# A change to a kernel

A Trainium2 kernel in Tile for eight cores. Each change is traced through the code before it is run; then its result is given, and at the end why.

## The inputs

From the reference program:

~~~python
D_MODEL = 1024
BATCH = 1
SEQ = 512
DEPTH = 1
DEC_BATCH = 1
DEC_SEQ = 1024
PAST_LEN = 128
HEAD_DIM = 64
N_HEADS = D_MODEL // HEAD_DIM
A_HEADS = N_HEADS // 2
A_KV_HEADS = 2
A_GROUP = A_HEADS // A_KV_HEADS
A_RADIUS = 128
B_HEADS = N_HEADS - A_HEADS
B_DILATIONS = ((128, 1), (512, 4), (2048, 16))
A_WIDTH = A_HEADS * HEAD_DIM
A_KV_WIDTH = A_KV_HEADS * HEAD_DIM
B_WIDTH = B_HEADS * HEAD_DIM
MIX_WIDTH = A_WIDTH + B_WIDTH
IN_WIDTH = A_WIDTH + 2 * A_KV_WIDTH + 3 * B_WIDTH
N_EXPERTS = 16
N_GROUPS = 4
EXPERTS_PER_GROUP = N_EXPERTS // N_GROUPS
TOP_K = 2
D_EXPERT = 256
D_SHARED = 256
DEEPNORM_ALPHA = (2 * DEPTH) ** 0.25
DEEPNORM_BETA = (8 * DEPTH) ** -0.25
LN_EPS = 1e-5
RMS_EPS = 1e-6
kernel_name = "hybrid_bidir_window_dilated_moe_encoder"
_drawn_inputs = setup_float32
def setup_float32(seed: int = 0) -> dict:
    key = jax.random.key(0)
    ks = jax.random.split(key, 22)
    nrm = jax.random.normal
    f32 = jnp.float32
    col_scale = jnp.concatenate([
        jnp.ones((A_WIDTH + A_KV_WIDTH,), f32),
        jnp.full((A_KV_WIDTH,), DEEPNORM_BETA, f32),
        jnp.ones((2 * B_WIDTH,), f32),
        jnp.full((B_WIDTH,), DEEPNORM_BETA, f32)])
    return {
        "x_prompt": nrm(ks[0], (BATCH, SEQ, D_MODEL), f32),
        "x_sample": nrm(ks[1], (DEC_BATCH, DEC_SEQ, D_MODEL), f32),
        "w_in": nrm(ks[2], (DEPTH, D_MODEL, IN_WIDTH), f32) * D_MODEL ** -0.5 * col_scale,
        "sink_a": nrm(ks[3], (DEPTH, A_HEADS), f32),
        "norm_a": 1.0 + 0.02 * nrm(ks[4], (DEPTH, A_WIDTH), f32),
        "norm_b": 1.0 + 0.02 * nrm(ks[5], (DEPTH, B_WIDTH), f32),
        "w_out": nrm(ks[6], (DEPTH, MIX_WIDTH, D_MODEL), f32) * MIX_WIDTH ** -0.5 * DEEPNORM_BETA,
        "ln1_g": 1.0 + 0.02 * nrm(ks[7], (DEPTH, D_MODEL), f32),
        "ln1_b": 0.02 * nrm(ks[8], (DEPTH, D_MODEL), f32),
        "w_router": nrm(ks[9], (D_MODEL, N_EXPERTS), f32) * D_MODEL ** -0.5,
        "router_bias": 0.01 * nrm(ks[10], (N_EXPERTS,), f32),
        "w_gate": nrm(ks[11], (DEPTH, N_EXPERTS, D_MODEL, D_EXPERT), f32) * D_MODEL ** -0.5,
        "w_up": nrm(ks[12], (DEPTH, N_EXPERTS, D_MODEL, D_EXPERT), f32) * D_MODEL ** -0.5,
        "w_down": nrm(ks[13], (DEPTH, N_EXPERTS, D_EXPERT, D_MODEL), f32) * D_EXPERT ** -0.5 * DEEPNORM_BETA,
        "ws_gate": nrm(ks[14], (DEPTH, D_MODEL, D_SHARED), f32) * D_MODEL ** -0.5,
        "ws_up": nrm(ks[15], (DEPTH, D_MODEL, D_SHARED), f32) * D_MODEL ** -0.5,
        "ws_down": nrm(ks[16], (DEPTH, D_SHARED, D_MODEL), f32) * D_SHARED ** -0.5 * DEEPNORM_BETA,
        "ln2_g": 1.0 + 0.02 * nrm(ks[17], (DEPTH, D_MODEL), f32),
        "ln2_b": 0.02 * nrm(ks[18], (DEPTH, D_MODEL), f32),
    }
def setup_float32(seed=0):
    import zlib
    import numpy as np
    out = dict(_drawn_inputs(seed))
    spreads = {}
    factors = {}
    for name, (base, spread) in spreads.items():
        noise = np.random.default_rng([zlib.crc32(name.encode()), seed]).standard_normal(out[name].shape)
        drawn = base * np.exp(spread * noise) if base else spread * noise
        out[name] = __import__('jax').numpy.asarray(drawn.astype(out[name].dtype))
    for name, factor in factors.items():
        out[name] = (out[name] * factor).astype(out[name].dtype)
    return out
def setup_inputs():
    return {k: jnp.asarray(v).astype(jnp.bfloat16) for k, v in setup_float32(0).items()}
~~~

## The kernel

This version passes the check below. Parts that the changes do not touch are left out, as marked.

~~~python
import contextlib
import ml_dtypes
import numpy as np
import concourse.bass as bass
from concourse import mybir
from concourse.replica_groups import get_cc_xor_peer_info
BF = mybir.dt.bfloat16
F32 = mybir.dt.float32
OP = mybir.AluOpType
AF = mybir.ActivationFunctionType
AX = mybir.AxisListType
ALL = ("core_a", "core_b", "hbm")
CAP = 48
# ... lines 14 to 68 left out
def strided(T, base, d, r, i0, n):
    return T[:, base + d * i0: base + d * (i0 + n)].rearrange("p (i r) -> p r i", r=d)[:, r, :]
def kernel(tc, ins, outs):
    nc = tc.nc
    pid = nc.partition_id()
    V, A, P, T = nc.vector, nc.scalar, nc.gpsimd, nc.tensor
# ... lines 75 to 79 left out
    def attention_true_max(cp, mixT, qT, kv, vk, V1, sink, ident):
        with tc.psum_pool(name="tmp", bufs=2) as pp, tc.sbuf_pool(name="tms", bufs=2, side="right") as sb:
            dist = sb.tile([128, 1920], F32, name="dist", bufs=1)
            nc.sync.dma_start(out=dist[:], in_=ds_d[0])
            slope = sb.tile([128, 2], F32, name="slope", bufs=1)
            nc.sync.dma_start(out=slope[:], in_=sl_d[bass.ds(pid, 1), :].partition_broadcast(128).rearrange("p a b -> p (a b)"))
            sinkf = sb.tile([128, 1], F32, name="sinkf", bufs=1)
            V.tensor_copy(out=sinkf[:], in_=sink[:])
            for hd in range(2):
                part = slice(64 * hd, 64 * hd + 64)
                keys = kv if hd == 0 else vk
                vals = slice(0, 64) if hd == 0 else slice(128, 192)
                bias = sb.tile([128, 1920], F32, name="bias", bufs=1)
                nc.sync.dma_start(out=bias[:], in_=ds_d[1 + hd])
                V.scalar_tensor_tensor(out=bias[:], in0=dist[:], scalar=slope[:, hd:hd + 1], in1=bias[:], op0=OP.mult, op1=OP.add)
                for seq in range(2):
                    base, L = 512 * seq, 512 * (seq + 1)
                    for qb in range(L // 128):
                        sm = sb.tile([128, 1024], F32, name="sm")
                        for c in range(0, L, 512):
                            ps = pp.tile([128, 512], F32, name="ps")
                            T.matmul(ps[:], qT[part, base + qb * 128:base + qb * 128 + 128], keys[part, base + c:base + c + 512], start=True, stop=True)
                            x = 896 - 128 * qb + c
                            V.scalar_tensor_tensor(out=sm[:, c:c + 512], in0=ps[:], scalar=0.125, in1=bias[:, x:x + 512], op0=OP.mult, op1=OP.add)
# ... lines 104 to 107 left out
                        V.tensor_scalar(out=st[:, 1:2], in0=st[:, 0:1], scalar1=-1.0, scalar2=None, op0=OP.mult)
                        A.activation(out=sm[:, 0:L], in_=sm[:, 0:L], func=AF.Exp, bias=st[:, 1:2], accum_out=st[:, 2:3])
                        if hd == 0:
                            A.activation(out=st[:, 3:4], in_=sinkf[:], func=AF.Exp, bias=st[:, 1:2])
                            V.tensor_tensor(out=st[:, 2:3], in0=st[:, 2:3], in1=st[:, 3:4], op=OP.add)
                        V.reciprocal(out=st[:, 2:3], in_=st[:, 2:3])
                        pn = sb.tile([128, 1024], BF, name="pn")
                        V.tensor_scalar(out=pn[:, 0:L], in0=sm[:, 0:L], scalar1=st[:, 2:3], scalar2=None, op0=OP.mult)
                        pt = pp.tile([128, 8, 128], BF, name="pt")
                        pT = sb.tile([128, 8, 128], BF, name="pT")
                        for k in range(L // 128):
                            T.transpose(pt[:, k], pn[:, k * 128:k * 128 + 128], ident)
                        V.tensor_copy(out=pT[:, 0:L // 128], in_=pt[:, 0:L // 128])
                        po = pp.tile([128, 128], F32, name="po")
                        for k in range(L // 128):
                            T.matmul(po[part], V1[:, base // 128 + k, vals], pT[:, k], start=(k == 0), stop=(k == L // 128 - 1))
                        j0 = 128 + 16 * qb if seq == 0 else 16 * qb
                        V.tensor_copy(out=mixT[part, :, j0:j0 + 16], in_=po[part].rearrange("p (j s) -> p s j", s=8))
    def body(slow, bad):
        A.preload_act_table_set("natural_log_exp_and_others")
        with tc.sbuf_pool(name="const", bufs=1) as cp:
            att_stack = contextlib.ExitStack()
            ap = att_stack.enter_context(tc.sbuf_pool(name="att", bufs=1, side="right"))
# ... lines 131 to 133 left out
            def wcols(c0):
                return w_in[0, :, bass.ds(c0, 64)].rearrange("(t p) c -> p t c", p=128)
# ... lines 136 to 143 left out
            hm = ap.tile([128, 1408], BF, name="hm")
            nc.sync.dma_start(out=cb[:], in_=cb_d[:, :])
            sink = cp.tile([128, 1], BF, name="sink")
# ... lines 147 to 154 left out
            nc.scalar.dma_start(out=sink[:], in_=ins["sink_a"][:, bass.ds(pid, 1)].partition_broadcast(128).rearrange("p a b -> p (a b)"))
            nc.sync.dma_start_transpose(out=xT[:, :, 512:1024], in_=xs[0, 0:512, :])
            nc.sync.dma_start(out=hm[:], in_=hm_d[bass.ds(pid, 1), :, :].rearrange("o p c -> (o p) c"))
            nc.sync.dma_start_transpose(out=xT[:, :, 1024:1536], in_=xs[0, 512:1024, :])
            g1T = cp.tile([128, 2, 8], BF, name="g1T")
            nc.sync.dma_start(out=g1T[:, 0], in_=ins["ln1_g"][0, :].rearrange("(t p) -> p t", p=128), allow_slow_non_contiguous=True)
            nc.sync.dma_start(out=g1T[:, 1], in_=ins["ln1_b"][0, :].rearrange("(t p) -> p t", p=128), allow_slow_non_contiguous=True)
            wr = cp.tile([128, 8, 16], BF, name="wr")
            nc.sync.dma_start(out=wr[:], in_=ins["w_router"][:, :].rearrange("(t p) e -> p t e", p=128))
            w_out = ins["w_out"]
            wor = cp.tile([128, 1024], BF, name="wor")
            nc.sync.dma_start(out=wor[0:64], in_=w_out[0, bass.ds(pid * 64, 64), :])
            nc.sync.dma_start(out=wor[64:128], in_=w_out[0, bass.ds(pid * 64 + 512, 64), :])
            ident = cb[:, 0:128]
# ... lines 169 to 177 left out
            nc.sync.dma_start(out=nrm[64:128, :], in_=ins["norm_b"][0, :].rearrange("(r p) -> p r", p=64), allow_slow_non_contiguous=True)
            rb = cp.tile([128, 16], BF, name="rb")
            nc.sync.dma_start(out=rb[:], in_=ins["router_bias"][:].partition_broadcast(128))
            held = []
            wo = cp.tile([128, 8, 1024], BF, name="wo")
            held.append(lambda: nc.sync.dma_start(out=wo[0:64], in_=w_out[0, 0:512, :].rearrange("(r p) c -> p r c", p=64)))
            held.append(lambda: nc.sync.dma_start(out=wo[64:128], in_=w_out[0, 512:1024, :].rearrange("(r p) c -> p r c", p=64)))
            wsg = cp.tile([128, 8, 256], BF, name="wsg")
            wsu = cp.tile([128, 8, 256], BF, name="wsu")
            wsgn = cp.tile([128, 8, 256], BF, name="wsgn")
            wsun = cp.tile([128, 8, 256], BF, name="wsun")
            held.append(lambda: nc.sync.dma_start(out=wsg[:], in_=ins["ws_gate"][0].rearrange("(t p) f -> p t f", p=128)))
            held.append(lambda: nc.sync.dma_start(out=wsu[:], in_=ins["ws_up"][0].rearrange("(t p) f -> p t f", p=128)))
            lnp = cp.tile([128, 4, 1024], BF, name="lnp")
            for i, nm in enumerate(["ln1_g", "ln1_b", "ln2_g", "ln2_b"]):
                held.append(lambda i=i, nm=nm: nc.sync.dma_start(out=lnp[:, i, :], in_=ins[nm][0, :].partition_broadcast(128)))
            lnq = cp.tile([128, 4, 512], BF, name="lnq")
            for i, nm in enumerate(["ln1_g", "ln1_b", "ln2_g", "ln2_b"]):
                for k in range(2):
                    held.append(lambda i=i, nm=nm, k=k: nc.sync.dma_start(out=lnq[64 * k:64 * k + 64, i, :], in_=ins[nm][0, 512 * k:512 * k + 512].partition_broadcast(64)))
            wsd = cp.tile([128, 2, 1024], BF, name="wsd")
            held.append(lambda: nc.sync.dma_start(out=wsd[:], in_=ins["ws_down"][0].rearrange("(t p) f -> p t f", p=128)))
            wg = cp.tile([128, 2, 8, 256], BF, name="wg")
            wu = cp.tile([128, 2, 8, 256], BF, name="wu")
# ... lines 202 to 208 stand in the diff
            ones = cp.tile([128, 512], BF, name="ones")
            V.memset(ones[:], 1.0)
            lzero = cp.tile([128, 128], BF, name="lzero")
# ... lines 212 to 219 stand in the diff
            g1f = cp.tile([128, 2, 8], F32, name="g1f")
            gal = cp.tile([128, 8], F32, name="gal")
            mixT = cp.tile([128, 8, 192], BF, name="mixT")
            mx = cp.tile([128, 8, 192], BF, name="mx")
            cs = cp.tile([128, 2, 16], F32, name="cs")
            wl = cp.tile([128, 2, 16], BF, name="wl")
            wlr = cp.tile([128, 8, 32], BF, name="wlr")
            wlr2 = cp.tile([128, 8, 32], BF, name="wlr2")
            def a2a(dst, src, pat, kind="rearrange"):
                with tc.collective(replica_groups=GROUPS, shared_outs=[dst], sems=1, **STREAM[slow]) as cc:
                    (recv,) = cc.sems
                    inc = cc.remote_dma_broadcast_einops(dst, src, remote_sem=recv, **{kind: pat})
                    cc.wait_inc(recv, inc, acquire=[dst])
            def a2a_pieces(steps, dst, pat):
                with tc.collective(replica_groups=GROUPS, shared_outs=dst, sems=len(steps), **STREAM[slow]) as cc:
                    sent = []
                    for recv, step in zip(cc.sems, steps):
                        to, src = step()
                        sent.append((recv, cc.remote_dma_broadcast_einops(to, src, remote_sem=recv, rearrange=pat), to))
                    for recv, inc, to in sent:
                        cc.wait_inc(recv, inc, acquire=[to])
            def gather(cc, recv, dst, src, stores):
                for arm in tc.SwitchCoreId([mybir.EngineType.Pool, mybir.EngineType.SP], n=256):
# ... lines 243 to 255 left out
            def transposes(dst, full, packed, ti):
                if ti == 0:
                    for t in range(8):
                        T.transpose(dst[:, t], full[:, t * 128:t * 128 + 128], ident)
                    return [(slice(4 * k, 4 * k + 4), dst[:, 4 * k:4 * k + 4]) for k in range(2)]
                for t in range(4):
                    T.transpose(dst[:, 2 * t:2 * t + 2].rearrange("p a n -> p (a n)"), packed[:, t * 128:t * 128 + 128], ident)
                return [(slice(4 * k, 4 * k + 4), dst[:].rearrange("p (t k) n -> p k t n", k=2)[:, k]) for k in range(2)]
            last_pv = []
            def keep_warm(pool, n, tag, after):
                w = pool.tile([128, 512], F32, name="warm", tag=tag)
                with tc.issue_after(after.ins):
                    for _ in range(n):
                        T.matmul(w[:], lzero[:], ones[:], start=True, stop=True)
            def hold(dma, ins):
                tc.add_manual_dep(dma.ins, ins.ins.name, mybir.DependencyInfo(mybir.DependencyClass.Sync, mybir.DependencyReason.DATA), reason="after the exchange")
            qT = ap.tile([128, 1536], BF, name="qT")
            vk = ap.tile([128, 1536], BF, name="vk")
            kv = ap.tile([128, 1536], BF, name="kv")
            kvs = ap.tile([128, 8, 192], BF, name="kvs")
            kvr = ap.tile([128, 8, 192], BF, name="kvr")
            V1 = ap.tile([128, 12, 192], BF, name="V1")
            V4 = ap.tile([128, 12, 128], BF, name="V4")
            P.memset(V1[:], 1.0)
            P.memset(V4[:], 1.0)
            lo_, hi_ = slice(0, 64), slice(64, 128)
            guard = cp.tile([128, 40], F32, name="guard")
            P.memset(guard[:], 0.0)
            slots = iter(range(39))
            def watch(rows):
                i = next(slots)
                return guard[rows, i:i + 1]
            def pin(op):
                return tc.keep_in_program_order(op)
            def mm(*args, **kw):
                return pin(T.matmul(*args, skip_group_check=True, **kw))
            attn = contextlib.ExitStack()
            accp = attn.enter_context(tc.psum_pool(name="accp", bufs=1))
            ep = attn.enter_context(tc.sbuf_pool(name="ep", bufs=4))
            pj = None
            def project(ch, g):
                c = slice(ch * 512, ch * 512 + 512)
                ps = pj.tile([128, 512], F32, name="proj", tag="pj")
                for t in range(8):
                    mm(ps[:], w2[:, t, g * 128:(g + 1) * 128], xT[:, t, c], start=(t == 0), stop=(t == 7))
                if g == 1:
                    pin(A.copy(out=vk[:, c], in_=ps[:]))
                else:
                    pin(V.tensor_copy(out=qT[:, c], in_=ps[:]))
            def key4(M, seq):
                if seq == 0:
                    return [strided(M, 0, 4, r, 0, 128) for r in range(4)]
                return [strided(M, 512, 4, r, kb * 128, 128) for r in range(4) for kb in range(2)]
            def tiles_of(M, lo, hi):
                return [M[:, i * 128:i * 128 + 128] for i in range(lo, hi)]
            def vtrans(dst, tiles, part):
                pst = pj.tile([128, 8, 64], BF, name="vtr", tag="pj")
                for i in range(len(tiles)):
                    pin(T.transpose(pst[:, i], tiles[i][part], ident[part, part]))
                pin(V.tensor_copy(out=dst, in_=pst[:, 0:len(tiles)]))
            def new_acc(init, tag):
                a = accp.tile([128, 512], F32, name="acc" + tag, tag=tag)
                mm(a[:], init[:], ones[:], start=True, stop=False)
                return a
            def pv(accs, lhsT, parr, q0, n):
                q = q0
                while q < q0 + n:
                    e = min(q0 + n, (q // 512 + 1) * 512)
                    last_pv[:] = [mm(accs[q // 512][:, q % 512:q % 512 + e - q], lhsT, parr[:, q - q0:e - q0], start=False, stop=False)]
                    q = e
            def finish(a, j0, c0, c1, num, den):
                n = c1 - c0
                den_sb = ep.tile([128, 1024], F32, name="den_sb", bufs=2)
                pin(A.activation(out=den_sb[num, 0:n], in_=a[den, c0:c1], func=AF.Ln))
                pin(A.activation(out=den_sb[num, 0:n], in_=den_sb[num, 0:n], func=AF.Exp, scale=-1.0, accum_out=watch(num)))
                pin(V.tensor_tensor(out=mixT[num, :, j0:j0 + n // 8], in0=a[num, c0:c1].rearrange("p (j s) -> p s j", s=8),
                                    in1=den_sb[num, 0:n].rearrange("p (j s) -> p s j", s=8), op=OP.mult))
            def softmax_part(s, a, b, masks):
                e = ep.tile([128, 1024], BF, name="e")
                p = ep.tile([128, 1024], BF, name="p")
                pin(A.activation(out=e[:, a:b], in_=s[:, a:b], func=AF.Exp, scale=0.125, accum_out=watch(slice(0, 128))))
                for c0, c1, m in masks:
                    pin(V.tensor_tensor(out=p[:, c0:c1], in0=e[:, c0:c1], in1=m, op=OP.mult))
                return p
            def band_b(sp, seq, kb0, n):
                base, L = 512 * seq, 512 * (seq + 1)
                s = sp.tile([128, 256 * n], F32, name="s")
                info = []
                for u in range(n):
                    kb = kb0 + u
                    lo, hi = max(0, kb * 128 - 64), min(L, kb * 128 + 192)
                    off = u * 256 + lo - (kb * 128 - 64)
                    info.append((kb, lo, hi, off))
                    mm(s[:, off:off + hi - lo], vk[hi_, base + kb * 128:base + kb * 128 + 128], qT[hi_, base + lo:base + hi], start=True, stop=True)
                a, b = info[0][3], info[-1][3] + info[-1][2] - info[-1][1]
                p = softmax_part(s, a, b, [(c, min(c - c % 512 + 512, b), hm[:, 384 + c % 512:384 + min(512, b - c + c % 512)]) for c in ([a] if b <= 512 else [a, 512])])
                def values(accs):
                    for kb, lo, hi, off in info:
                        pv(accs, V1[:, base // 128 + kb, 64:192], p[:, off:off + hi - lo], lo, hi - lo)
                return values
            def dilated_b(sp, seq, r0):
                k4 = key4(vk, seq)
                if seq == 0:
                    s = sp.tile([128, 512], F32, name="s")
                    for r in range(4):
                        mm(s[:, r * 128:r * 128 + 128], k4[r][hi_], strided(qT, 0, 4, r, 0, 128)[hi_], start=True, stop=True)
                    p = softmax_part(s, 0, 512, [(128 * r, 128 * r + 128, hm[:, 896:1024]) for r in range(4)])
                    def values(accs):
                        for r in range(4):
                            mm(strided(accs[0], 0, 4, r, 0, 128), V4[:, r, :], p[:, 128 * r:128 * r + 128], start=False, stop=False)
                    return values
                s = sp.tile([128, 1024], F32, name="s")
                for i in range(2):
                    for kb in range(2):
                        c = 512 * i + 256 * kb
                        mm(s[:, c:c + 256], k4[(r0 + i) * 2 + kb][hi_], strided(qT, 512, 4, r0 + i, 0, 256)[hi_], start=True, stop=True)
                p = softmax_part(s, 0, 1024, [(512 * i, 512 * i + 512, hm[:, 896:1408]) for i in range(2)])
                def values(accs):
                    for i in range(2):
                        for kb in range(2):
                            for bk in range(2):
# ... lines 377 to 399 stand in the diff
                        mm(w[:], lzero[:], ones[:], start=True, stop=True)
                warm(6)
                for ti, n in TOK:
                    pst = pj.tile([128, 8, n], BF, name="xot", tag="pj")
                    (t0, p0), (t1, p1) = transposes(pst, x0, x0p, ti)
                    V.tensor_copy(out=xoT[:, t0, ti * 128:ti * 128 + n], in_=p0)
                    A.copy(out=xoT[:, t1, ti * 128:ti * 128 + n], in_=p1)
                for g in range(2):
                    ps = pj.tile([128, 192], F32, name="kvp", tag="pj")
                    for t in range(8):
                        for k in range(2):
                            mm(ps[64 * k:64 * k + 64], wkv[:, t, 128 * k + 64 * g:128 * k + 64 * g + 64], xoT[:, t], start=(t == 0), stop=(t == 7))
                    src = ps[:].unsqueeze(1).to_broadcast([128, 4, 192])
                    if g == 0:
                        V.tensor_copy(out=kvs[:, 0:4], in_=src)
                    else:
                        A.copy(out=kvs[:, 4:8], in_=src)
                for i in range(3):
                    P.tensor_copy(out=kvr[:, 0, i:i + 1], in_=xT[:, 7, 512 * i + 511:512 * i + 512])
                a2a(kvr[:], kvs[:], "R p S t -> S p R t")
                got_kv = P.tensor_copy(out=kv[:, 0:512].rearrange("p (j c) -> p j c", c=8), in_=kvr[:, :, 128:192].rearrange("p c j -> p j c"))
                P.tensor_copy(out=kv[:, 512:1536].rearrange("p (j c) -> p j c", c=8), in_=kvr[:, :, 0:128].rearrange("p c j -> p j c"))
                for load in held[:2]:
# ... lines 423 to 432 stand in the diff
                warm(3)
                project(0, 1)
                project(0, 0)
                vtrans(V4[:, 0:4, 64:128], key4(vk, 0), lo_)
                vtrans(V1[:, 0:4, 128:192], tiles_of(vk, 0, 4), lo_)
                if not slow:
                    accs = [new_acc(lzero, "a")]
                    todo = [band_b(sp, 0, 0, 2), band_b(sp, 0, 2, 2)]
                project(1, 1)
                if not slow:
                    todo.append(dilated_b(sp, 0, 0))
                    todo[0](accs)
                    todo[1](accs)
                project(1, 0)
                if not slow:
# ... lines 448 to 513 stand in the diff
            att_stack.close()
            gsum = cp.tile([128, 2], F32, name="gsum")
            V.tensor_reduce(out=gsum[:, 0:1], in_=guard[:], axis=AX.X, op=OP.add)
            V.tensor_scalar(out=gsum[:, 1:2], in0=gsum[:, 0:1], scalar1=1e13, scalar2=None, op0=OP.is_lt)
            a2a(mx[:], mixT[:], "R p S t -> S p R t")
            with tc.sbuf_pool(name="moe", bufs=1) as mp:
                zn0 = mp.tile([128, 1024], BF, name="zn0")
                zn1 = mp.tile([128, 512], BF, name="zn1")
                x1b = mp.tile([128, 1024], BF, name="x1b")
                x1p = mp.tile([128, 512], BF, name="x1p")
                x1T = mp.tile([128, 8, 192], BF, name="x1T")
                sc = mp.tile([128, 2, 16], F32, name="sc")
                def halves_of(z, ti):
                    return [z[:, 0], z[:, 1]] if ti == 0 else [z[:]]
                def moments(parts, mv, st=None):
                    done = st is not None
                    if not done:
                        st = mp.tile([128, 2, 6], F32, name="st", bufs=2)
                    for h, part in enumerate(parts):
                        if h or not done:
                            V.bn_stats(out=st[:, h], in_=part)
                    if len(parts) == 1:
                        P.tensor_copy(out=st[0:64, 1], in_=st[64:128, 0])
                        V.tensor_copy(out=st[64:128, 1], in_=st[0:64, 0])
                    V.bn_aggr(out=mv, in_=st[:])
                def rsqrt_of(mv, rs, nm):
                    A.activation(out=rs, in_=mv[:, :, 1], func=AF.Ln, bias=eps[:, 1:2])
                    A.activation(out=rs, in_=rs, func=AF.Exp, scale=-0.5)
                    V.scalar_tensor_tensor(out=nm, in0=mv[:, :, 0], scalar=-1.0, in1=rs, op0=OP.mult, op1=OP.mult)
                def weigh(zn, prm, g, b, out, hs_, eng):
                    eng.tensor_tensor(out=out[:, hs_], in0=zn[:, hs_], in1=prm[:, g, hs_], op=OP.mult)
                    eng.tensor_tensor(out=out[:, hs_], in0=out[:, hs_], in1=prm[:, b, hs_], op=OP.add)
                def layer_norm2(parts, out, st=None):
                    mv = mp.tile([128, 1, 2], F32, name="mv", bufs=2)
                    rs = mp.tile([128, 2], F32, name="rs", bufs=2)
                    zn = mp.tile([128, 1024], BF, name="zn", bufs=2)
                    moments(parts, mv[:, 0], st)
                    rsqrt_of(mv, rs[:, 0:1], rs[:, 1:2])
                    for h, part in enumerate(parts):
                        hs_ = slice(h * 512, h * 512 + 512)
                        A.activation(out=zn[:, hs_], in_=part, func=AF.Identity, scale=rs[:, 0:1], bias=rs[:, 1:2])
                        weigh(zn, lnp if len(parts) == 2 else lnq, 2, 3, out, hs_, V)
                        yield hs_
                def both_halves(z, lhsT, rhs0, rhs1, start, stop):
                    T.matmul(z[0:64], lhsT, rhs0, start=start, stop=stop, skip_group_check=True)
                    return T.matmul(z[64:128], lhsT, rhs1, start=start, stop=stop, skip_group_check=True)
# ... lines 560 to 566 left out
                S = mp.tile([128, 2, 2, 8, CAP], BF, name="S")
# ... lines 568 to 570 left out
                if slow:
                    zacc = [mp.tile([128, 512], F32, name="zacc%d" % i) for i in range(3)]
                def build_s(e, rd):
                    for ti in range(2):
                        V.tensor_tensor(
                            out=S[:, e, ti], in0=iota1[:, rd * CAP:rd * CAP + CAP].unsqueeze(1).to_broadcast([128, 8, CAP]),
                            in1=pm1[:, ti].rearrange("p (s e) -> p s e", e=2)[:, :, e:e + 1].to_broadcast([128, 8, CAP]), op=OP.is_equal)
                silus = []
                def swiglu(out, pg, pu, shape):
                    t = mp.tile([128] + shape, BF, name="sw%d" % shape[-1], bufs=2)
                    silus.append(A.activation(out=t[:], in_=pg, func=AF.Silu))
                    V.tensor_tensor(out=out, in0=t[:], in1=pu, op=OP.mult)
# ... lines 583 to 588 left out
                def shared_weights(pool, last):
                    P.tensor_tensor(out=wsgn[:], in0=wsg[:], in1=g1f[:, 0].unsqueeze(2).to_broadcast([128, 8, 256]), op=OP.mult)
                    P.tensor_tensor(out=wsun[:], in0=wsu[:], in1=gal[:].unsqueeze(2).to_broadcast([128, 8, 256]), op=OP.mult)
                    pb = pool.tile([128, 2, 2], F32, name="pb", tag="z1")
                    with after(last):
                        for k, w in enumerate((wsg, wsu)):
                            for ft in range(2):
                                for t in range(8):
                                    T.matmul(pb[:, k, ft:ft + 1], w[:, t, ft * 128:ft * 128 + 128], g1T[:, 1, t:t + 1], start=(t == 0), stop=(t == 7))
                    return pb
                sbias = mp.tile([128, 2, 2], F32, name="sbias")
                def shared_transposes(pool):
                    for ti, n in TOK:
                        xtp = pool.tile([128, 8, n], BF, name="xtp", tag="z%d" % ti)
                        for t, part in transposes(xtp, zn0, zn1, ti):
                            last = A.copy(out=x1T[:, t, ti * 128:ti * 128 + n], in_=part)
                    with after(last):
                        A.preload_act_table_set("silu_and_others")
                def shared_expert(pool, ft):
                    pgu = pool.tile([128, 2, 192], F32, name="pgu", tag=("z2", "z0")[ft])
                    for k, w in enumerate((wsgn, wsun)):
                        for t in range(8):
                            T.matmul(pgu[:, k], w[:, t, ft * 128:ft * 128 + 128], x1T[:, t], start=(t == 0), stop=(t == 7))
                    return pgu
                def shared_gate(pgu, ft):
                    sw = mp.tile([128, 192], BF, name="sw", bufs=2)
                    A.activation(out=sw[:], in_=pgu[:, 0], func=AF.Silu, bias=sbias[:, 0, ft:ft + 1])
                    V.scalar_tensor_tensor(out=hs[:, ft], in0=pgu[:, 1], scalar=sbias[:, 1, ft:ft + 1], in1=sw[:], op0=OP.add, op1=OP.mult)
                shared_pool = contextlib.ExitStack()
                shp = shared_pool.enter_context(tc.psum_pool(name="shp", bufs=1))
                with tc.psum_pool(name="zp", bufs=1) as zp:
# ... lines 620 to 622 left out
                    first = V.tensor_tensor(out=sq[:, 0:5], in0=mx[:, 0:5], in1=mx[:, 0:5], op=OP.mult)
                    for e in range(2):
                        for w, src, pat in ((wg, "w_gate", "(t p) f -> p t f"), (wu, "w_up", "(t p) f -> p t f"), (wd, "w_down", "(t p) f -> p t f")):
                            hold(nc.sync.dma_start(out=w[:, e], in_=ins[src][0, e].rearrange(pat, p=128)), first)
                    A.activation(out=sq[:, 5:8], in_=mx[:, 5:8], func=AF.Square)
                    for h in range(2):
                        T.matmul(zps[0][:, h], ident, x0[:, h * 512:h * 512 + 512], start=True, stop=False, skip_group_check=True)
                    T.matmul(zps[1][:], ident, x0p[:], start=True, stop=False, skip_group_check=True)
                    T.matmul(lgt[:].rearrange("p t k e -> p (t k e)"), lzero[:], ones[:, 0:64], start=True, stop=False, skip_group_check=True)
                    for t in range(8):
                        T.matmul(lg[0], xoT[:, t, 0:128], rw[:, :, t], start=False, stop=False, skip_group_check=True)
                        both_halves(lg[1], xoT[:, t, 128:192], rw[:, :, t], rw[:, :, t], False, False)
                    ms = zp.tile([128, 512], F32, name="ms", tag="ms")
                    for r in range(8):
                        last_ms = T.matmul(ms[:, 0:192], bd, sq[:, r], start=(r == 0), stop=(r == 7))
                    A.activation(out=rstd[:], in_=ms[:, 0:192], func=AF.Ln, bias=eps[:, 0:1])
                    A.activation(out=rstd[:], in_=rstd[:], func=AF.Exp, scale=-0.5)
                    for r in range(8):
                        V.scalar_tensor_tensor(out=mxn[:, r], in0=mx[:, r], scalar=nrmf[:, r:r + 1], in1=rstd[:], op0=OP.mult, op1=OP.mult)
                    keep_warm(shp, 5, "z0", last_ms)
                    for r in range(8):
                        l = mxn[:, r, 0:128]
                        for h in range(2):
                            T.matmul(zps[0][:, h], l, wo[:, r, h * 512:h * 512 + 512], start=False, stop=(r == 7), skip_group_check=True)
                        T.matmul(lg[0], l, wlr2[:, r], start=False, stop=(r == 7), skip_group_check=True)
                    for r in range(8):
                        l = mxn[:, r, 128:192]
                        both_halves(zps[1], l, wo[:, r, 0:512], wo[:, r, 512:1024], False, r == 7)
                        last_z = both_halves(lg[1], l, wlr2[:, r], wlr2[:, r], False, r == 7)
                    keep_warm(shp, 12, "z0", last_z)
# ... lines 653 to 659 left out
                    V.tensor_reduce(out=l1[:], in_=lgt[:].rearrange("p t k e -> p t e k"), axis=AX.X, op=OP.add)
# ... lines 661 to 696 left out
                    cmpg, eqg, _ = rank_parts(gs[:], 2, "g", V)
# ... lines 698 to 846 left out
                                py = yp.tile([128, 512], F32, name="py")
# ... lines 848 to 886 left out
~~~

## The check

Each version is built for the chip and then run in the instruction-level simulator with its race detector on. The run must end, and the outputs must be finite and agree with the reference within bounds. A version can fail by a data race, a semaphore race, a deadlock, NaN or inf, wrong values, a read of memory that it has not written, or a refusal by the build. The simulator fills memory that was never written with NaN and refuses most reads of bytes that still belong to an earlier tile. Tile gives a tile its slot at its first write; tiles of one tag take their slots in the order in which the code first writes them, while other ready work may be reordered; a deadlock over slots is found when the kernel is built. The race detector takes semaphore waits and drains, with what follows from them, as order. Queue order serves between TensorE's matmuls and transposes, except in the row-tile case below; on another engine it does not order a compute instruction's write after an earlier compute instruction's read, whatever the distance. It also counts as data races, when nothing orders them, two engines on one PSUM bank and 32-partition quadrant, reads included; two matmuls from different row tiles of one tiling mode into one bank and quadrant; and two Pool instructions in which different Q7 cores both read or both write the same 16 partitions, the cores being counted from each operand's start partition. A wait on an engine's compute instruction covers its earlier compute instructions. Most reads of SBUF or PSUM bytes last written under another tensor's name are refused, padding included.

## Change 1, to the kernel above

~~~diff
--- before.py
+++ after.py
@@ -202,7 +202,6 @@
             wd = cp.tile([128, 2, 2, 1024], BF, name="wd")
             nrmf = cp.tile([128, 8], F32, name="nrmf")
             esink = cp.tile([128, 1], F32, name="esink")
-            A.activation(out=esink[:], in_=sink[:], func=AF.Exp)
             eps = cp.tile([128, 2], F32, name="eps")
             P.memset(eps[:, 1:2], 1e-5 / ALPHA ** 2)
             P.memset(eps[:, 0:1], 1e-6)
@@ -212,8 +211,6 @@
             V.memset(lzero[:], 0.0)
             lsink = cp.tile([128, 128], BF, name="lsink")
             V.memset(lsink[:], 0.0)
-            V.tensor_copy(out=lsink[0:1, 64:128], in_=esink[0:1, :].to_broadcast([1, 64]))
-            V.tensor_tensor(out=lsink[32:33, 64:128], in0=esink[32:33, :].to_broadcast([1, 64]), in1=lsink[0:1, 64:128], op=OP.subtract)
             rw32 = cp.tile([128, 2, 8, 16], F32, name="rw32")
             rwu = cp.tile([128, 2, 2, 8, 16], BF, name="rwu")
             rw = cp.tile([128, 2, 8, 16], BF, name="rw")
@@ -377,23 +374,49 @@
                                 c = 512 * i + 256 * kb + 128 * bk
                                 mm(strided(accs[bk], 0, 4, r0 + i, 0, 128), V4[:, 4 + (r0 + i) * 2 + kb, :], p[:, c:c + 128], start=False, stop=False)
                 return values
-            def band_a(sp, seq, kb0):
+            def band_a(sp, seq, kb0, n):
                 base, nkb = 512 * seq, 4 * (seq + 1)
-                s = sp.tile([128, 1024], F32, name="s")
+                s = sp.tile([128, 512 * n], F32, name="s")
                 info = []
-                for u in range(2):
+                for u in range(n):
                     kb = kb0 + u
                     lo, hi = max(0, kb - 1) * 128, min(nkb, kb + 2) * 128
                     off = 128 + 384 * u + lo - (kb - 1) * 128
                     info.append((kb, lo, hi, off))
                     mm(s[:, off:off + hi - lo], kv[lo_, base + kb * 128:base + kb * 128 + 128], qT[lo_, base + lo:base + hi], start=True, stop=True)
-                a, b = info[0][3], info[1][3] + info[1][2] - info[1][1]
-                p = softmax_part(s, a, b, [(a, 512, hm[:, a - 128:384]), (512, b, hm[:, 0:b - 512])])
+                a, b = info[0][3], info[-1][3] + info[-1][2] - info[-1][1]
+                p = softmax_part(s, a, b, [(a, min(b, 512), hm[:, a - 128:min(b, 512) - 128])] + ([(512, b, hm[:, 0:b - 512])] if n == 2 else []))
                 def values(accs):
                     for kb, lo, hi, off in info:
                         pv(accs, V1[:, base // 128 + kb, 0:128], p[:, off:off + hi - lo], lo, hi - lo)
                 return values
-            with tc.psum_pool(name="pj", bufs=3) as pj, tc.psum_pool(name="sp", bufs=2) as sp:
+            woT = ap.tile([128, 8, 128], BF, name="woT")
+            def router_wo():
+                pst = pj.tile([128, 8, 128], BF, name="wot", tag="pj")
+                for t in range(8):
+                    pin(T.transpose(pst[:, t], wor[:, t * 128:t * 128 + 128], ident))
+                pin(V.tensor_copy(out=woT[:], in_=pst[:]))
+            def router_sums():
+                pc = pj.tile([128, 2, 16], F32, name="pc", tag="pj")
+                for t in range(8):
+                    for k in range(2):
+                        mm(pc[:], ones[:, 0:128], rwu[:, k, :, t], start=(t + k == 0), stop=(t + k == 8))
+                pin(V.tensor_copy(out=cs[:], in_=pc[:]))
+                pin(V.scalar_tensor_tensor(out=rw32[:, 0], in0=cs[:, 0].unsqueeze(1).to_broadcast([128, 8, 16]), scalar=-1.0 / 1024, in1=rw32[:, 0], op0=OP.mult, op1=OP.add))
+                pin(V.tensor_copy(out=rw[:, 0], in_=rw32[:, 0]))
+                pin(V.tensor_tensor(out=rw[:, 1], in0=rw32[:, 0], in1=rw[:, 0], op=OP.subtract))
+            def router_rows():
+                pw = pj.tile([128, 16], F32, name="pw", tag="pj")
+                for t in range(8):
+                    for k in range(2):
+                        mm(pw[:], woT[:, t], rw[:, k, t], start=(t + k == 0), stop=(t + k == 8))
+                pin(V.tensor_copy(out=wl[:, 0], in_=pw[:]))
+                pin(V.tensor_tensor(out=wl[:, 1], in0=pw[:], in1=wl[:, 0], op=OP.subtract))
+                a2a(wlr[:], wl[:].rearrange("p a e -> p (a e)"), "R p c -> S p R c", "repeat")
+                arrived = P.tensor_copy(out=wlr2[:], in_=wlr[:])
+                for load in held[2:]:
+                    hold(load(), arrived)
+            with tc.psum_pool(name="pj", bufs=2) as pj, tc.psum_pool(name="sp", bufs=2) as sp:
                 def warm(n):
                     w = pj.tile([128, 512], F32, name="warm", tag="pj")
                     for _ in range(n):
@@ -423,10 +446,6 @@
                     hold(load(), got_kv)
                 with tc.issue_after(got_kv.ins):
                     P.tensor_scalar(out=nrmf[:], in0=nrm[:], scalar1=1.0 / ALPHA, scalar2=None, op0=OP.mult)
-                    for i in range(2):
-                        P.tensor_tensor(out=rw32[:, i], in0=wr[:], in1=g1T[:, i].unsqueeze(2).to_broadcast([128, 8, 16]), op=OP.mult)
-                    P.tensor_copy(out=rwu[:, 0], in_=rw32[:])
-                    P.tensor_tensor(out=rwu[:, 1], in0=rw32[:], in1=rwu[:, 0], op=OP.subtract)
                     P.tensor_copy(out=g1f[:], in_=g1T[:])
                     P.tensor_scalar(out=gal[:], in0=g1f[:, 0], scalar1=1.0 / ALPHA, scalar2=None, op0=OP.mult)
                     P.tensor_copy(out=guard[:, 39:40], in_=esink[:])
@@ -448,66 +467,60 @@
                     todo[2](accs)
                     finish(accs[0], 128, 0, 512, hi_, lo_)
                 vtrans(V1[:, 4:8, 128:192], tiles_of(vk, 4, 8), lo_)
+                pin(A.activation(out=esink[:], in_=sink[:], func=AF.Exp))
+                pin(V.tensor_copy(out=lsink[0:1, 64:128], in_=esink[0:1, :].to_broadcast([1, 64])))
+                pin(V.tensor_tensor(out=lsink[32:33, 64:128], in0=esink[32:33, :].to_broadcast([1, 64]), in1=lsink[0:1, 64:128], op=OP.subtract))
+                for i in range(2):
+                    pin(V.tensor_tensor(out=rw32[:, i], in0=wr[:], in1=g1T[:, i].unsqueeze(2).to_broadcast([128, 8, 16]), op=OP.mult))
+                pin(V.tensor_copy(out=rwu[:, 0], in_=rw32[:]))
+                pin(V.tensor_tensor(out=rwu[:, 1], in0=rw32[:], in1=rwu[:, 0], op=OP.subtract))
+                router_wo()
                 project(2, 1)
+                router_sums()
+                vtrans(V1[:, 0:4, 0:64], tiles_of(kv, 0, 4), hi_)
+                if not slow:
+                    todo = [band_a(sp, 0, 0, 1), band_a(sp, 0, 1, 1)]
+                    acc_a = [new_acc(lsink, "a")]
                 project(2, 0)
+                if not slow:
+                    todo[0](acc_a)
+                    todo.append(band_a(sp, 0, 2, 1))
+                    todo[1](acc_a)
+                    todo.append(band_a(sp, 0, 3, 1))
+                router_rows()
                 vtrans(V1[:, 8:12, 128:192], tiles_of(vk, 8, 12), lo_)
                 vtrans(V4[:, 4:12, 64:128], key4(vk, 1), lo_)
-            woT = ap.tile([128, 8, 128], BF, name="woT")
-            def router_wo():
-                pst = pj.tile([128, 8, 128], BF, name="wot", tag="pj")
-                for t in range(8):
-                    pin(T.transpose(pst[:, t], wor[:, t * 128:t * 128 + 128], ident))
-                pin(V.tensor_copy(out=woT[:], in_=pst[:]))
-            def router_sums():
-                pc = pj.tile([128, 2, 16], F32, name="pc", tag="pj")
-                for t in range(8):
-                    for k in range(2):
-                        mm(pc[:], ones[:, 0:128], rwu[:, k, :, t], start=(t + k == 0), stop=(t + k == 8))
-                V.tensor_copy(out=cs[:], in_=pc[:])
-                V.scalar_tensor_tensor(out=rw32[:, 0], in0=cs[:, 0].unsqueeze(1).to_broadcast([128, 8, 16]), scalar=-1.0 / 1024, in1=rw32[:, 0], op0=OP.mult, op1=OP.add)
-                V.tensor_copy(out=rw[:, 0], in_=rw32[:, 0])
-                V.tensor_tensor(out=rw[:, 1], in0=rw32[:, 0], in1=rw[:, 0], op=OP.subtract)
-            def router_rows():
-                pw = pj.tile([128, 16], F32, name="pw", tag="pj")
-                for t in range(8):
-                    for k in range(2):
-                        mm(pw[:], woT[:, t], rw[:, k, t], start=(t + k == 0), stop=(t + k == 8))
-                V.tensor_copy(out=wl[:, 0], in_=pw[:])
-                V.tensor_tensor(out=wl[:, 1], in0=pw[:], in1=wl[:, 0], op=OP.subtract)
-                a2a(wlr[:], wl[:].rearrange("p a e -> p (a e)"), "R p c -> S p R c", "repeat")
-                arrived = P.tensor_copy(out=wlr2[:], in_=wlr[:])
-                for load in held[2:]:
-                    hold(load(), arrived)
-            with tc.psum_pool(name="pj1", bufs=1) as pj, tc.psum_pool(name="sp2", bufs=2) as sp:
-                beside = {1: lambda: router_wo(), 2: lambda: vtrans(V1[:, 0:4, 0:64], tiles_of(kv, 0, 4), hi_),
-                          3: lambda: vtrans(V1[:, 4:12, 0:64], tiles_of(kv, 4, 12), hi_), 5: lambda: router_sums(), 7: lambda: router_rows()}
-                accs = {}
-                def accumulators(key):
-                    if key not in accs:
-                        accs[key] = [new_acc(lzero if key == "b1" else lsink, tag) for tag in (["a"] if key == "a0" else ["b0", "b1"])]
-                    return accs[key]
-                units = [("b1", lambda: band_b(sp, 1, 0, 4), []), ("b1", lambda: band_b(sp, 1, 4, 4), []),
-                         ("b1", lambda: dilated_b(sp, 1, 0), []), ("b1", lambda: dilated_b(sp, 1, 2), [(0, 0, 0, 512), (1, 64, 0, 512)]),
-                         ("a0", lambda: band_a(sp, 0, 0), []), ("a0", lambda: band_a(sp, 0, 2), [(0, 128, 0, 512)]),
-                         ("a1", lambda: band_a(sp, 1, 0), []), ("a1", lambda: band_a(sp, 1, 2), []),
-                         ("a1", lambda: band_a(sp, 1, 4), [(0, 0, 0, 512)]), ("a1", lambda: band_a(sp, 1, 6), [(1, 64, 0, 512)])]
-                values, ends = [], []
-                for i in range(len(units) + 2):
-                    if not slow:
+                if not slow:
+                    todo[2](acc_a)
+                    todo[3](acc_a)
+                vtrans(V1[:, 4:12, 0:64], tiles_of(kv, 4, 12), hi_)
+            with tc.psum_pool(name="sp2", bufs=2) as sp:
+                if not slow:
+                    acc_b, acc_c = [], []
+                    def opened(accs, init, tags):
+                        while len(accs) < len(tags):
+                            accs.append(new_acc(init, tags[len(accs)]))
+                        return accs
+                    units = [(lambda: band_b(sp, 1, 0, 4), "b", []), (lambda: band_b(sp, 1, 4, 4), "b", []),
+                             (lambda: dilated_b(sp, 1, 0), "b", []), (lambda: dilated_b(sp, 1, 2), "b", [0, 1]),
+                             (lambda: band_a(sp, 1, 0, 2), "c", []), (lambda: band_a(sp, 1, 2, 2), "c", []),
+                             (lambda: band_a(sp, 1, 4, 2), "c", [0]), (lambda: band_a(sp, 1, 6, 2), "c", [1])]
+                    values, ends = [], [(acc_a[0], 128, 0, 512, lo_, hi_)]
+                    for i in range(len(units) + 2):
                         if i < len(units):
-                            values.append(units[i][1]())
+                            values.append(units[i][0]())
                         if ends:
                             finish(*ends.pop(0))
                         if i >= 2:
-                            key, _, end = units[i - 2]
-                            values[i - 2](accumulators(key))
-                            ends += [(accs[key][k], j0, c0, c1) + ((hi_, lo_) if key == "b1" else (lo_, hi_)) for k, j0, c0, c1 in end]
-                    if i in beside:
-                        beside[i]()
-                for args in ends:
-                    finish(*args)
-                if not slow:
-                    keep_warm(pj, 4, "pj", last_pv[-1])
+                            _, head, end = units[i - 2]
+                            accs = opened(acc_b, lzero, ["b0", "b1"]) if head == "b" else opened(acc_c, lsink, ["c", "a"])
+                            values[i - 2](accs)
+                            ends += [(accs[k], 64 * k, 0, 512) + ((hi_, lo_) if head == "b" else (lo_, hi_)) for k in end]
+                    for args in ends:
+                        finish(*args)
+                    warm_tile = sp.tile([128, 1024], F32, name="warm", tag="s")
+                    for i in range(4):
+                        mm(warm_tile[:, 0:512], lzero[:], ones[:], start=True, stop=True)
             attn.close()
             if slow:
                 attention_true_max(cp, mixT, qT, kv, vk, V1, sink, ident)
~~~

### Trace

1. The hunks in order:
 - Hunk 1 removes `A.activation(out=esink[:], in_=sink[:], func=AF.Exp)` from the prologue; SBUF tile `esink` is touched.
 - Hunk 2 removes the two Vector writes into `lsink[0:1, 64:128]` and `lsink[32:33, 64:128]`.
 - Hunk 3 gives `band_a` a count `n`, with `s` of `512 * n` columns; it moves `woT` and the router functions earlier, pins more Vector work, and cuts pool `pj` from 3 to 2 buffers.
 - Hunk 4 removes the Pool writes of `rw32` and `rwu` from the block issued after `got_kv`; the other Pool lines there stay.
 - Hunk 5 puts the `esink`, `lsink`, `rw32` and `rwu` writes after `vtrans(V1[:, 4:8, 128:192], ...)`, moves sequence 0 of `band_a` and the router work into the first pool block, drops pool `pj1`, adds accumulator tag "c", reuses tag "a", and takes the last warm tile from tag "s".

2. PSUM banks. In the first block `accp` has tags a, b0, b1 and c with one buffer each, which is 4 banks. `pj` has 2. In that block `s` has at most 512 fp32 columns (`band_b` with n=2, `dilated_b` of sequence 0, `band_a` with n=1), so `sp` takes 2. The sum is 8. In the second block `accp` takes 4 and `sp2` has 1024 columns, 2 banks times 2 buffers, which is 4. The sum is again 8, the bank count that the Trainium skill gives in its PSUM page. The space closes exactly.

3. `band_a` columns with n=1, sequence 0. For kb=0: lo=0, hi=256, off=128+0+128=256, so columns 256 to 512 and mask `hm[:, 128:384]`, 256 wide. For kb=1: lo=0, hi=384, off=128, columns 128 to 512, mask `hm[:, 0:384]`. For kb=2: lo=128, hi=512, off=128, the same width. For kb=3: lo=256, hi=512, off=128, columns 128 to 384, mask `hm[:, 0:256]`. Every slice is inside 512 and widths match. With n=2 and kb0=6: u=1 has lo=768, hi=1024, off=512, b=768, mask `hm[:, 0:256]`; no matmul crosses column 512. The indices hold.

4. Does tag "a" form a slot cycle? Three tiles take it: the first for `band_b`/`dilated_b` of sequence 0, ended by `finish(accs[0], 128, 0, 512, hi_, lo_)`; then `acc_a`, written by `new_acc(lsink, "a")` after that finish; then the second tile of `acc_c`. `ends` starts with the entry for `acc_a[0]`, so i=0 pops it and calls `finish`. `opened(acc_c, ...)` first runs at i=6, where `units[4]` is consumed. Each reader precedes the next first write. No cycle.

5. Are the accumulators complete when finished? Unit 3 is consumed at i=5 and queues both b halves, popped at i=6 and i=7. Unit 6 (kb 4 and 5) covers queries 384 to 896, and queues `accs[0]` at i=8. Unit 7 (kb 6 and 7) starts at query 640, so it touches only `accs[1]`. The finish of half 0 at i=9 misses nothing. Half 1 is finished after the loop.

6. Value and router operands. `V1[:, 0:4, 0:64]` is written by `vtrans` before the first `todo[0](acc_a)`; `V1[:, 4:12, 0:64]` is written before the second pool opens, ahead of `units[4]`. `V4[:, 4:12, 64:128]` is also written before it. `rw32` and `rwu` are written before `router_sums`, and `woT` by `router_wo` before `router_rows`. These reads have earlier writers. The watch slots come to 15 softmax parts plus 6 finishes, 21 of 39.

7. Vector instructions with inputs in different quadrants: `lsink[32:33, 64:128]` takes `esink[32:33]` and `lsink[0:1]`, which start in quadrants 1 and 0. The Trainium skill's Vector page warns of a hang with a later two-input instruction on the same quadrant. The next Vector instructions read `wr` and `g1T` from partition 0, and `read2` of the `lsink` instruction is its in1 in quadrant 0, so the shape is exposed unless a wait or a held start intervenes. The output moves from quadrant 1 (`lsink[32:33]`) to quadrant 0 (`rw32`), which makes the next instruction held by that page's model. Tile also orders such pairs. This closes.

8. Who writes `esink` before each read? Its readers are the two `lsink` lines and `P.tensor_copy(out=guard[:, 39:40], in_=esink[:])`. The last is a context line in hunk 4, so it stays in the block under `with tc.issue_after(got_kv.ins):`. That block comes before `warm(3)`, `project(0, 1)` and everything in hunk 5.

9. The only write of `esink` was the activation that hunk 1 removes. The new one, `pin(A.activation(out=esink[:], in_=sink[:], func=AF.Exp))`, stands in hunk 5, after `project(1, 0)` and after `vtrans(V1[:, 4:8, 128:192], ...)`. Could an unprinted line write it in between? The tile is made just above the removed line; lines left out after that and before the guard copy are only 243 to 255, the body of `gather`, a function that is only defined there. No writer remains.

10. Could dependency tracking move the read behind the new activation? Tile records dependencies from accesses in traced order, so the copy, traced first, has no write to depend on, and the later activation becomes a write after that read. The copy therefore reads 128 partitions of a tile that has no earlier write and, by the slot rule, no slot yet. The bytes are unwritten, or belong to something else. The fault does not depend on the schedule or on `slow`, since the line is outside any `if not slow`.

11. What would follow if the read were let through? A NaN in `guard[:, 39:40]` would enter `gsum` through `tensor_reduce`, but that is later than the read itself. The unwritten read is met first.

12. Weighing: the banks, tag order, column ranges, quadrant hold and router reads close. The guard copy of `esink` ahead of its moved writer does not close and is certain. The forecast is a refused read of memory that was never written, with NaN in the guard as the less likely form of the same fault.

Verdict before the run: it reads memory that it has not written, or goes out of bounds (chance of passing: 3 in 100).

### Result

The version read memory that it had not written, or went out of bounds.

~~~text
concourse.bass_interp.WorkerFailure: Worker process crashed during simulation: 3 (exit code 1), 4 (exit code 1), 8 (exit code 1)
Worker 3 raised RuntimeError: Attempt to read data for sbuf tensor esink_161 (id: 34) accessed memory that's uninitialized
(The other workers' errors are in this exception's `raised`, and on stderr.)
~~~

## Trying a fix

Steps 8 to 10 found this fault. Tile `esink_161` (id 34) in the message of worker 3 is the `esink` of `P.tensor_copy(out=guard[:, 39:40], in_=esink[:])`, left before its moved writer. The repair must put that copy behind the pinned activation.

~~~diff
--- before.py
+++ after.py
@@ -449,5 +449,4 @@
                     P.tensor_copy(out=g1f[:], in_=g1T[:])
                     P.tensor_scalar(out=gal[:], in0=g1f[:, 0], scalar1=1.0 / ALPHA, scalar2=None, op0=OP.mult)
-                    P.tensor_copy(out=guard[:, 39:40], in_=esink[:])
                 warm(3)
                 project(0, 1)
@@ -469,4 +468,5 @@
                 vtrans(V1[:, 4:8, 128:192], tiles_of(vk, 4, 8), lo_)
                 pin(A.activation(out=esink[:], in_=sink[:], func=AF.Exp))
+                P.tensor_copy(out=guard[:, 39:40], in_=esink[:])
                 pin(V.tensor_copy(out=lsink[0:1, 64:128], in_=esink[0:1, :].to_broadcast([1, 64])))
                 pin(V.tensor_tensor(out=lsink[32:33, 64:128], in0=esink[32:33, :].to_broadcast([1, 64]), in1=lsink[0:1, 64:128], op=OP.subtract))
~~~

The copy is now traced after the only write of `esink`, so it waits for the activation, and column 39 of `guard` is still written before `gsum` reads it. No tile, bank or watch slot is added. The copy touches no bytes that another Pool instruction writes at the same time. The remaining risk is a second fault in the reordered attention or router work that the early stop hid; banks, tags and columns recount cleanly. Chance of passing: 84 in 100.

The patched version passed the check.

The run confirms that the moved copy ends the refused read and that the reordered attention and router work, which the early stop could have hidden, passes the simulated check; the patched version was not run on a chip. The patch cures the fault. It gives up only the copy's early place behind `got_kv`: the Pool copy now waits for the later activation. The printed lines show no other early reader of `esink`.

## Why change 1 failed

The deciding rule, no read of unwritten memory, comes from the check. Before the change, the prologue activation protected the same copy: it was traced first, so the copy waited for it. On a chip (not run) the copy would take whatever bytes the partitions held, so the sum in `gsum` would include those bytes in place of exp(sink). Whether an output would suffer is unclear, because the lines that use `gsum[:, 1:2]` are left out.

The trace in hindsight. Steps 8 to 10 decided it and hold. Recounting agrees on 4 + 2 + 2 = 8 and 4 + 4 = 8 banks, on the column ranges, and on 15 + 6 = 21 watch slots of 39.

Step 9 leaned on left-out lines 243 to 255 as the body of `gather`; the message fits that no writer was hidden there. Step 10 left open whether the bytes were unwritten or another tile's; the message says uninitialized. The patched version, which keeps the banks, tags and router order, passed, so the check met no second fault in them; that holds for the simulator only. Step 7 concerns a hang that the check does not say it models, and no chip was run, so the pass does not settle it.

To carry over. When a change moves the only write of a tile later, list every reader of that tile, including small copies kept as context lines, and confirm that each still comes after the write in traced order.
